# A change to a kernel

A Trainium2 kernel in raw Bass for eight cores. Each change is traced through the code before it is run; then its result is given, and at the end why.

## The inputs

From the reference program:

~~~python
D_MODEL = 1024
BATCH = 2
SEQ = 16384
DEPTH = 4
DEC_BATCH = 8
DEC_SEQ = 32
PAST_LEN = 4096
CHUNK = 64
D_MIX = D_MODEL
D_A = D_MIX // 2
N_A_HEADS = 4
A_HEAD_DIM = D_A // N_A_HEADS
GMLP_CHUNK = 128
D_B = D_MIX // 4
POOL_WINDOWS = (2, 4, 8, 16)
N_POOL_GROUPS = len(POOL_WINDOWS)
POOL_GROUP = D_B // N_POOL_GROUPS
POOL_HIST = max(POOL_WINDOWS) - 1
D_C = D_MIX - D_A - D_B
CONV_W = 3
CONV_HIST = CONV_W - 1
D_IN = 2 * D_A + D_B + 3 * D_C
D_FF = 11 * D_MODEL // 4
EPS = 1e-6
kernel_name = 'hybrid_stream_gmlp_pool_shortconv'
def setup_inputs(seed: int = 0) -> dict:
    key = jax.random.key(seed)
    ks = jax.random.split(key, 24)
    f32 = jnp.float32
    nrm = lambda k, s, sc: jax.random.normal(k, s, f32) * sc
    return {
        'x_prompt': nrm(ks[0], (BATCH, SEQ, D_MODEL), 1.0),
        'x_sample': nrm(ks[1], (DEC_BATCH, DEC_SEQ, D_MODEL), 1.0),
        'state_pool': nrm(ks[2], (DEPTH, DEC_BATCH, POOL_HIST, D_B), 1.0),
        'state_conv': nrm(ks[3], (DEPTH, DEC_BATCH, CONV_HIST, D_C), 1.0),
        'state_ffn_conv': nrm(ks[4], (DEPTH, DEC_BATCH, CONV_HIST, 2 * D_FF), 1.0),
        'norm1_g': 1.0 + nrm(ks[5], (DEPTH, D_MODEL), 0.02),
        'w_in': nrm(ks[6], (DEPTH, D_MODEL, D_IN), D_MODEL ** -0.5),
        'w_s': nrm(ks[7], (DEPTH, N_A_HEADS, GMLP_CHUNK, GMLP_CHUNK), 0.5 * GMLP_CHUNK ** -0.5),
        'b_s': 1.0 + nrm(ks[8], (DEPTH, N_A_HEADS, GMLP_CHUNK), 0.1),
        'w_pool': nrm(ks[9], (DEPTH, N_POOL_GROUPS, POOL_GROUP, POOL_GROUP), POOL_GROUP ** -0.5),
        'pool_scale': 1.0 + nrm(ks[10], (DEPTH, D_B), 0.1),
        'w_conv': nrm(ks[11], (DEPTH, CONV_W, D_C), CONV_W ** -0.5),
        'w_out': nrm(ks[12], (DEPTH, D_MIX, D_MODEL), D_MIX ** -0.5),
        'norm2_g': 1.0 + nrm(ks[13], (DEPTH, D_MODEL), 0.02),
        'w_up': nrm(ks[14], (DEPTH, D_MODEL, 2 * D_FF), D_MODEL ** -0.5),
        'w_fconv': nrm(ks[15], (DEPTH, CONV_W, 2 * D_FF), CONV_W ** -0.5),
        'b_fconv': nrm(ks[16], (DEPTH, 2 * D_FF), 0.02),
        'w_down': nrm(ks[17], (DEPTH, D_FF, D_MODEL), D_FF ** -0.5),
        'final_g': 1.0 + nrm(ks[18], (D_MODEL,), 0.02),
    }
~~~

## The kernel

This version passes the check below. Parts that the changes do not touch are left out, as marked.

~~~python
import numpy as np
import concourse.bass as bass
import concourse.mybir as mybir
from contextlib import ExitStack
# ... lines 5 to 10 stand in the diff
KC = 8
DEPTH = 4
DFF = 2816
NJ = 22
NCH = 44
EPS = 1e-6
SAMP = 32
MAIN = 4096
SHIFT = 18
HALO = 384
GAP = 2
PX = 14
NTOK = HALO + MAIN + SHIFT
NOUT = MAIN + SHIFT
TAIL0 = HALO + MAIN
NSLOT = 8
SLOT = KC * 256
SQW = 484
NF = 2
# ... lines 30 to 35 left out
O_PSC = O_FG + KC
# ... lines 37 to 44 left out
NCST = O_M01 + 2
class Tile:
    def __init__(self, idx, tok0, T, cut, last, out=None):
        self.idx = idx
        self.tok0 = tok0
        self.T = T
# ... lines 51 to 61 left out
        self.first = idx == 0
        self.last = last
# ... lines 64 to 67 left out
    def outs(self, l):
        return [(self.D[l], self.cut[l]), (self.cut[l], self.T)]
    def n1(self, l):
# ... lines 71 to 75 left out
def make_tiles():
    ts = [Tile(0, 0, 1024, (576, 640, 704, 704), False, out=(128, 256, 384, 384))]
# ... lines 78 to 84 stand in the diff
NBACK = 2
LEAD = NJ - NBACK
NSH = 5
DN_ORDER = [(m, gi) for gi in range(2) for m in range(2)] + [(m, gi) for m in range(2, NSH) for gi in range(2)] + \
# ... lines 89 to 95 stand in the diff
    mid = t.D[l] + half
    todo = [(j, [(a0, a1)], 0) for j in range(NFRONT)] + [(j, [(b0, b1)], 1) for j in range(NFRONT)]
    todo += [(j, [(a0, mid), (mid, b1)], 1) for j in range(NFRONT, LEAD)]
    todo += [(j, [(a0, a1)], 0) for j in range(LEAD, NJ)] + [(j, [(b0, b1)], 1) for j in range(LEAD, NJ)]
    out, at, had = [], 0, {}
    for p, (j, cols, ui) in enumerate(todo):
        if len(cols) == 2:
            at += at % 2
        fi, fh = at // 2 % NF, at % 2
        at += len(cols)
        spots = [(fi, fh + i) for i in range(len(cols))]
        before = [had[s] for s in spots if s in had]
        out.append((j, cols, ui, fi, fh, max(before) if before else None))
        for s in spots:
            had[s] = p
    return out
# ... lines 112 to 114 left out
        self.at = at
# ... lines 116 to 118 left out
class Line:
    def __init__(self, eng):
        self.eng = eng
        self.past = {}
        self.dma_start = eng.dma_start
    def wait_ge(self, sem, value):
        if self.past.get(sem.name, 0) < value:
            self.past[sem.name] = value
# ... lines 127 to 136 stand in the diff
    for _ in range(2):
        nc, counts = program(counts)
    return nc
def program(known):
    nc = bass.Bass("TRN2", target_bir_lowering=False)
    tiles = TILES
    TMAX = max(t.T for t in tiles)
    TW = max(t.T - t.base for t in tiles)
    T1 = max(t.T for t in tiles if t.idx % 2 == 1)
    NCHK = (TMAX + 127) // 128
    def din(name, shape):
        return nc.dram_tensor(name, list(shape), F32, kind="ExternalInput").ap()
    def dout(name, shape):
        return nc.dram_tensor(name, list(shape), F32, kind="ExternalOutput").ap()
# ... lines 151 to 160 left out
    sffn_d = din("sffn", [128, DEPTH * NCH, 2])
    w_in_d = din("w_in_r", [DEPTH, 6, 128, SLOT])
# ... lines 163 to 169 stand in the diff
    o_conv = dout("conv_o", [128, DEPTH, 2, 2, 2])
    o_ffn = dout("ffn_o", [128, DEPTH, NCH, 2, 2])
# ... lines 172 to 174 left out
    cst = sb("cst_t", [128, NCST], F32)
# ... lines 176 to 180 left out
    ring = sb("ring", [128, NSLOT, SLOT], BF16)
    xbuf = [sb("m_x0", [128, KC, TMAX], F32), sb("m_x1", [128, KC, T1], F32)]
# ... lines 183 to 191 left out
    fix = sb("fix", [128, DEPTH * NCH, 2], F32)
    class Carver:
# ... lines 194 to 197 left out
        def skip(self, shape, dt):
            esz = 4 if dt == F32 else 2
            self.off = (self.off + 31) // 32 * 32
            o = self.off
            self.off += int(np.prod(shape[1:])) * esz
            self.top = max(self.top, self.off)
            return (o, shape, dt)
        def view(self, spec):
            o, shape, dt = spec
            n = int(np.prod(shape[1:]))
# ... lines 208 to 214 stand in the diff
    cv = Carver()
    s_u = cv.skip([128, 4, TW], F32)
# ... lines 217 to 221 left out
    s_Q = cv.skip([128, 2, 2 + TW], F32)
    s_d = (s_Q[0], [128, 2, TW], BF16)
# ... lines 224 to 235 stand in the diff
    nq = [cv.t[:, nqo + i * SQW:nqo + (i + 1) * SQW] for i in range(6)]
# ... lines 237 to 257 left out
    ps = nc.alloc_psum_tensor("ps", [128, 8, 512], F32)
    def C(off, n=1):
        return cst[:, off:off + n]
    S = {}
    value = {}
    steps = {}
    def up(name, *step):
        value[name] = value.get(name, 0) + 1
        steps[(name,) + step] = value[name]
        return S[name], 1
    def up16(name, *step):
        value[name] = value.get(name, 0) + 16
        steps[(name,) + step] = value[name]
        return S[name], 16
# ... lines 272 to 281 stand in the diff
        if pos < P_U:
            return "pv", n, tiles[n // DEPTH].chunks(n % DEPTH)[-1][0] // 128
        if pos < P_GB:
            return "pu", n, 2 * (pos - P_U) + 1, 1
        if pos < P_OUT:
            return "pgate", n, 1, 1
        if pos < P_UP:
            return "pout", n, 1, 2 * (pos - P_OUT) + 1
# ... lines 290 to 297 stand in the diff
            return w_in_d[l, pos]
        if pos < P_U:
            return w_v_d[l, pos - P_V]
        if pos < P_OUT:
            return w_in_d[l, pos - 2]
        if pos < P_UP:
# ... lines 304 to 310 stand in the diff
    acc_at = {}
# ... lines 312 to 327 left out
        kind, n, i = nid
# ... lines 329 to 336 left out
        kind, n, i = nid
# ... lines 338 to 343 left out
    def scratch(nid, i):
        a, e_ = span(nid)
        return (nq if nid[0] == "n2" else yq)[i][:, 0:e_ - a]
    def total(nid):
        return scratch(nid, 2 if nid[0] == "n1" and nid[1] % DEPTH == 0 else nid[2])
    def dn_norm(n, gi):
# ... lines 350 to 355 stand in the diff
        nb = [0]
        def take(*step):
            b = nb[0] % 8
            nb[0] += 1
            if emptied[b] is not None:
                pe.wait_ge(*at(*emptied[b]))
            emptied[b] = step
            return b
        def ones(nid):
            n = span(nid)[1] - span(nid)[0]
            b = take("ln", *nid)
            bank_of["pn", nid] = b
            pe.wait_ge(*at("init", "ones"))
            pe.wait_ge(*at(*sum_step(nid)))
            eng.matmul(ps[:, b, 0:n], ones_b[:], accb[:, acc_at[nid], 0:n], start=True, stop=True).then_inc(*up("pn", *nid))
        def direct(nid, buf, off):
            n = span(nid)[1] - span(nid)[0]
            b = take("ln", *nid)
            bank_of["pn", nid] = b
            pe.wait_ge(*at("init", "ones"))
            pe.wait_ge(*at("dsa", *nid))
            if nid[2] == 0:
                pe.wait_ge(*at("dsv", *nid))
            for k in range(KC):
                mm = eng.matmul(ps[:, b, 0:n], ones_b[:], buf[:, k, off:off + n], start=k == 0, stop=k == KC - 1)
            mm.then_inc(*up("pn", *nid))
# ... lines 382 to 384 left out
        def mixer(t, l, n):
            T = t.T
# ... lines 387 to 521 left out
        def ffn(t, l, n):
            lag = up_lag(t, l)
            done = 0
            for p, (j, cols, ui, fi, fh, _) in enumerate(plan_of(t, l)):
# ... lines 526 to 528 left out
                for t_ in range(2):
# ... lines 530 to 532 left out
                    for i, (a, e_) in enumerate(cols):
# ... lines 534 to 544 left out
                        for k in range(KC):
                            if j == 0 and t_ == 0 and ui == 0 and k in (0, 4, 6):
                                pe.wait_ge(*at("h", "n2", n, 0, {0: 3, 4: 5, 6: 7}[k]))
# ... lines 548 to 561 stand in the diff
                    opened[m, gi] = take("xd", n, gi, m)
# ... lines 563 to 572 stand in the diff
            for g, (m, gi) in enumerate(DN_ORDER):
                if (m, gi) == (NSH + 1, 1):
                    ones(dn_norm(n, 0))
                if m == 0:
                    part(0, gi, 0, LEAD)
                    part(1, gi, 0, LEAD)
# ... lines 579 to 585 stand in the diff
                mixer(t, l, t.idx * DEPTH + l)
                ffn(t, l, t.idx * DEPTH + l)
        ones(("nf", len(tiles) - 1, 1))
    def scalar_program(eng):
# ... lines 590 to 604 stand in the diff
            square_at[nid, k] = si
            place = (nid[0] == "n2", si)
# ... lines 607 to 613 stand in the diff
            act.wait_ge(*at("pn", *nid))
            eng.activation(out=rstd[:, a:e_], in_=ps[:, bank_of["pn", nid], 0:e_ - a], func=AF.Ln, bias=C(O_EPS),
                           scale=1.0 / D).then_inc(*up("ln", *nid))
            act.wait_ge(*at("ln", *nid))
            eng.activation(out=rstd[:, a:e_], in_=rstd[:, a:e_], func=AF.Exp, scale=-0.5).then_inc(*up("rs", *nid))
        def direct(nid, buf, off, step):
            x = xbuf[0]
            a, e_ = span(nid)
            for k in range(0, KC, step):
                if k == 0:
                    act.wait_ge(*at(*{0: ("xa",), 2: ("xc",), 1: ("xe",)}[nid[2]]))
                if k == 4 and nid[2] == 0:
                    act.wait_ge(*at("xb"))
                sq = eng.activation(out=buf[:, k, off:off + e_ - a], in_=x[:, k, a:e_], func=AF.Square)
            sq.then_inc(*up("dsa", *nid))
        def mixer(t, l, n):
            T, F, Q0, M = t.T, t.F[l], t.Q[l], t.M[l]
# ... lines 631 to 637 stand in the diff
            eng.activation(out=P[:, :, F:F + 16], in_=phist[:, l, :, :], func=AF.Copy).then_inc(*up("hist", n, 0))
            eng.activation(out=Q[:, :, Q0:Q0 + 2], in_=qhist[:, l, :, :], func=AF.Copy).then_inc(*up("hist", n, 1))
# ... lines 640 to 642 left out
            def take_acc(gi, j):
                c0, c1 = (Q0, t.cin[l]) if gi == 0 else (t.cin[l], T)
# ... lines 645 to 730 left out
        def ffn(t, l, n):
            T = t.T
# ... lines 733 to 744 left out
            for p, (j, cols, ui, fi, fh, before) in enumerate(plan):
# ... lines 746 to 749 left out
                for t_ in range(2):
# ... lines 751 to 764 left out
                    eng.activation(out=fscr[t_][fi][:, fh:fh + np_, 0:w], in_=ps[:, b:b + np_, 2:w + 2], func=AF.Identity,
                                   bias=C(O_BF + l * NCH + c), scale=C(O_WF + (l * NCH + c) * 3 + 2)).then_inc(*up("ev", n, p, t_))
                if p:
                    gate(p - 1)
                if np_ == 2 and crossing:
# ... lines 770 to 775 stand in the diff
                act.wait_ge(*at("xd", n, gi, m))
# ... lines 777 to 784 stand in the diff
            for l in range(DEPTH):
# ... lines 786 to 788 left out
    def vector_program(eng):
        dve = Line(eng)
        def scale(nid, ka, kb):
            a, e_ = span(nid)
# ... lines 793 to 810 left out
        def finish_sum(nid):
            n = span(nid)[1] - span(nid)[0]
            pair, last = scratch(nid, square_at[nid, KC - 2]), scratch(nid, square_at[nid, KC - 1])
            dve.wait_ge(*at("sq", *nid, KC - 1))
            eng.tensor_tensor(out=pair, in0=pair, in1=last, op=ALU.add).then_inc(*up("pp", *nid))
            dve.wait_ge(*at("add", *nid, KC - 3))
            dve.wait_ge(*at("pp", *nid))
            eng.tensor_tensor(out=accb[:, acc_at[nid], 0:n], in0=total(nid), in1=pair, op=ALU.add).then_inc(*up("sumv", *nid))
# ... lines 819 to 828 left out
            eng.tensor_copy(out=bsh, in_=bsf).then_inc(*up("prep", "b0"))
            dve.wait_ge(*at("prep", "b0"))
            eng.tensor_tensor(out=bsr, in0=bsf, in1=bsh, op=ALU.subtract).then_inc(*up("prep", "b1"))
            dve.wait_ge(*at("prep", "b1"))
            eng.tensor_scalar(out=bsf, in0=bsh, scalar1=C(O_M01), scalar2=None, op0=ALU.mult).then_inc(*up("prep", "b2"))
# ... lines 834 to 840 left out
            eng.tensor_tensor(out=fix[:], in0=sffn, in1=wf[:, :, 0:1].broadcast_to([128, nn, 2]), op=ALU.mult).then_inc(*up("prep", "f0"))
            eng.tensor_tensor(out=ftmp, in0=sffn[:, :, 1:2], in1=wf[:, :, 1:2], op=ALU.mult).then_inc(*up("prep", "f1"))
            dve.wait_ge(*at("prep", "f1"))
            eng.tensor_tensor(out=fix[:, :, 0:1], in0=fix[:, :, 0:1], in1=ftmp, op=ALU.add).then_inc(*up("prep", "fix"))
# ... lines 845 to 849 left out
            def product(gi, j):
                c0, c1 = (Q0, t.cin[l]) if gi == 0 else (t.cin[l], T)
                dve.wait_ge(*at("acc", n, gi, j))
                dve.wait_ge(*at("pin", n, gi, 1, j))
                eng.tensor_tensor(out=Q[:, j, 2 + c0:2 + c1], in0=ps[:, bank_of["pin", n, gi, 1, j], 0:c1 - c0], in1=acc[:, j, c0:c1],
                                  op=ALU.mult).then_inc(*up("q", n, gi, j))
# ... lines 856 to 924 left out
        def ffn(t, l, n):
# ... lines 926 to 928 left out
            for p, (j, cols, ui, fi, fh, _) in enumerate(plan):
# ... lines 930 to 932 left out
                for t_ in range(2):
# ... lines 934 to 937 left out
                    eng.scalar_tensor_tensor(out=buf, in0=ps[:, b:b + np_, 1:w + 1], scalar=C(wo + 1), in1=buf, op0=ALU.mult,
                                             op1=ALU.add).then_inc(*up("tap", n, p, t_, 1))
# ... lines 940 to 945 stand in the diff
                    scale(dn_norm(n, 0), 0, KC)
                dve.wait_ge(*at("pdn", n, gi, m))
                eng.tensor_tensor(out=x[:, m, c0:c1], in0=ps[:, bank_of["pdn", n, gi, m], 0:c1 - c0], in1=x[:, m, c0:c1],
                                  op=ALU.add).then_inc(*up("xd", n, gi, m))
                if l == DEPTH - 1 and not t.last and g in (0, 2):
                    scale(("n1", n + 1, g // 2), 0, KC)
                if m == KC - 1:
                    finish_sum(dn_norm(n, gi))
                    if gi == 0 and t.first and l < DEPTH - 1 and t.V[l + 1] < HALO:
                        a0 = t.V[l + 1]
# ... lines 956 to 961 stand in the diff
        eng.memset(ones_b[:], 1.0).then_inc(*up("init", "ones"))
        nid = ("n1", 0, 0)
# ... lines 964 to 970 stand in the diff
        for t in tiles:
# ... lines 972 to 975 left out
        scale(("nf", len(tiles) - 1, 1), 0, KC)
# ... lines 977 to 990 stand in the diff
                pool.wait_ge(*at("sq", *nid, k))
                if k > 1:
                    pool.wait_ge(*at("add", *nid, k - 1))
                eng.tensor_tensor(out=s, in0=s, in1=scratch(nid, square_at[nid, k]), op=ALU.add).then_inc(*up("add", *nid, k))
        def mixer(t, l, n):
            F = t.F[l]
# ... lines 997 to 1019 left out
        def ffn(t, l, n):
            plan = plan_of(t, l)
            last = t.last
            crossing = [(("n1", n + 1, i), k) for i in range(2) for k in range(KC)] if l == DEPTH - 1 and not last else []
            def gate(p):
                j, cols, ui, fi, fh, _ = plan[p]
                np_, w = len(cols), cols[0][1] - cols[0][0]
                pool.wait_ge(*at("silu", n, p))
                pool.wait_ge(*at("tap", n, p, 1))
                if last and ui == 1:
                    pool.wait_ge(*at("fixed", n, p, 1))
# ... lines 1031 to 1040 stand in the diff
                    if k == KC - 1:
                        w1 = span(nid)[1] - span(nid)[0]
                        pair, end = scratch(nid, square_at[nid, KC - 2]), scratch(nid, square_at[nid, KC - 1])
                        pool.wait_ge(*at("sq", *nid, KC - 1))
                        eng.tensor_tensor(out=pair, in0=pair, in1=end, op=ALU.add).then_inc(*up("add", *nid, KC - 2))
                        pool.wait_ge(*at("add", *nid, KC - 2))
                        eng.tensor_tensor(out=accb[:, acc_at[nid], 0:w1], in0=total(nid), in1=pair, op=ALU.add).then_inc(*up("sump", *nid))
                if last and ui == 1:
                    a0 = t.T - SAMP - cols[-1][0]
                    for t_ in range(2):
                        buf = fscr[t_][fi][:, fh + np_ - 1, a0:a0 + 2]
                        pool.wait_ge(*at("prep", "fix"))
                        pool.wait_ge(*at("tap", n, p, t_))
                        eng.tensor_tensor(out=buf, in0=buf, in1=fix[:, l * NCH + t_ * NJ + j, :], op=ALU.add).then_inc(*up("fixed", n, p, t_))
# ... lines 1055 to 1067 stand in the diff
        eng.dma_start(out=wpool[:], in_=wpool_d).then_inc(*up16("wp"))
        for i in range(5, NSLOT):
            load(i)
        for t in tiles:
            org[0] = t.base
            for l in range(DEPTH):
                mixer(t, l, t.idx * DEPTH + l)
# ... lines 1075 to 1082 stand in the diff
            eng.dma_start(out=dst, in_=src).then_inc(*up16("st%d" % i, nst[0]))
            return "st%d" % i, nst[0]
        def load_x(t):
            x = xbuf[t.idx % 2]
# ... lines 1087 to 1092 stand in the diff
            c0, c1 = t.outs(DEPTH - 1)[gi]
            a, e_ = max(c0, HALO if t.first else 0), min(c1, t.nreal)
            o0 = t.tok0 + a - HALO
# ... lines 1096 to 1102 stand in the diff
        eng.dma_start(out=xbuf[0][:, 0:4, 96:ca], in_=xT[:, 0:4, 96:ca]).then_inc(*up16("xa"))
        eng.dma_start(out=cst[:], in_=cst_d).then_inc(*up16("cst"))
        eng.dma_start(out=xbuf[0][:, :, 0:96], in_=xT[:, :, 0:96]).then_inc(*up16("xc"))
        eng.dma_start(out=xbuf[0][:, :, ca:tiles[0].T], in_=xT[:, :, ca:tiles[0].T]).then_inc(*up16("xe",))
        for pos in (3, 4):
            sp.wait_ge(*at(*slot(0, pos)))
        for i_, (dst, src) in zip("abcdefgh", [
                (wsTf, wsT_d), (maskt, mask_d), (wsCf[0:LC], wsC_d), (maskC[0:LC], maskC_d), (bsf, bs2_d), (sffn, sffn_d),
                (pso[:, :, 1, :, :], spool_d), (qso[:, :, 1, :, :], sconv_d)]):
            eng.dma_start(out=dst, in_=src).then_inc(*up16("i" + i_))
        for t in tiles:
            for l in range(DEPTH):
# ... lines 1115 to 1128 stand in the diff
        eng.dma_start(out=o_pool, in_=pso[:]).then_inc(*up16("misc", 0))
        eng.dma_start(out=o_conv, in_=qso[:]).then_inc(*up16("misc", 1))
        sp.wait_ge(*at("ups", nlast, NCH - 1))
        eng.dma_start(out=o_ffn, in_=upst[:]).then_inc(*up16("misc", 2))
# ... lines 1133 to 1144 left out
        for nid in seq:
# ... lines 1146 to 1172 left out
def prep_shared(inp):
    f = lambda k: np.asarray(inp[k], np.float32)
    w_in, w_out, w_up, w_down = f("w_in"), f("w_out"), f("w_up"), f("w_down")
    sh = {}
    cols = [12, 13, 14, 15, 8, 9, 0, 1, 2, 3, 10, 11]
# ... lines 1178 to 1180 left out
    wv = w_in[:, :, 512:1024].reshape(DEPTH, 2, 4, 128, 512)
    sh["w_v_r"] = np.ascontiguousarray(wv.transpose(0, 1, 3, 2, 4)).reshape(DEPTH, 2, 128, 4 * 512)
    wo = w_out.reshape(DEPTH, KC, 128, 4, 2, 128)
    sh["w_out_r"] = np.ascontiguousarray(wo.transpose(0, 3, 2, 4, 1, 5)).reshape(DEPTH, 4, 128, SLOT)
# ... lines 1185 to 1192 stand in the diff
    mask = (k[:, None] <= k[None, :]).astype(np.float32)
    sh["mask"] = mask
# ... lines 1195 to 1212 left out
    wp = f("w_pool")
# ... lines 1214 to 1247 left out
    sh = prep_shared(inp)
    xp = np.asarray(inp["x_prompt"], np.float32)
    xs = np.asarray(inp["x_sample"], np.float32)
    sp = np.asarray(inp["state_pool"], np.float32)
# ... lines 1252 to 1298 left out
    outs = (y_prompt, y_sample, new_pool_p, new_conv_p, new_ffn_p, new_pool_s, new_conv_s, new_ffn_s, new_v_s)
    return tuple(np.ascontiguousarray(o, dtype=np.float32) for o in outs)
def kernel(**inputs):
    return run(inputs)
~~~

## The check

Each version is built for the chip and then run in the instruction-level simulator with its race detector on. The run must end, and the outputs must be finite and agree with the reference within bounds. A version can fail by a data race, a semaphore race, a deadlock, NaN or inf, wrong values, a read of memory that it has not written, or a refusal by the build. The simulator fills memory that was never written with NaN and refuses most reads of bytes that still belong to an earlier tile.

## Change 1, to the kernel above

~~~diff
--- before.py
+++ after.py
@@ -5,6 +5,7 @@
 from concourse.bass_utils import run_bass_kernel_spmd
 F32 = mybir.dt.float32
 BF16 = mybir.dt.bfloat16
+F16 = mybir.dt.float16
 ALU = mybir.AluOpType
 AF = mybir.ActivationFunctionType
 D = 1024
@@ -78,7 +79,7 @@
     for i in range(1, 4):
         ts.append(Tile(i, 1024 + 896 * (i - 1), 896, (448,) * DEPTH, False))
     t0 = 1024 + 896 * 3
-    ts.append(Tile(4, t0, NTOK - t0 + GAP + SAMP, (416,) * DEPTH, True))
+    ts.append(Tile(4, t0, NTOK - t0 + GAP + SAMP, (410,) * DEPTH, True))
     return ts
 TILES = make_tiles()
 NFRONT = 4
@@ -89,7 +90,22 @@
     [(m, gi) for gi in range(2) for m in range(NSH, KC)]
 OUT_KS = [0, 1, 2, 3, 6, 7, 4, 5]
 P_IN, P_V, P_U, P_GB, P_OUT, P_UP, P_DN = 0, 3, 5, 7, 8, 12, 34
-NPOS = 45
+NPAIR = NJ // 2
+BLK = NPAIR * 128
+A11, A12, A22, S1, S2, S3, S4, A21 = range(8)
+LEFT = {1: A11, 2: A12, 3: S4, 4: A22, 5: S1, 6: S2, 7: S3}
+DN_SEVEN = [(1, 0), (1, 1), (5, 0), (5, 1), (6, 0), (6, 1), (2, 0), (7, 0), (2, 1), (7, 1), (3, 0), (4, 0), (3, 1), (4, 1),
+            (1, 2), (1, 3), (6, 2), (6, 3), (2, 2), (7, 2), (2, 3), (7, 3), (4, 2), (4, 3), (5, 2), (5, 3), (3, 2), (3, 3)]
+def seven(n):
+    return n >= DEPTH and n % DEPTH < DEPTH - 1
+def npos(n):
+    return P_DN + (len(DN_SEVEN) if seven(n) else 2 * KC)
+FIRST = [0]
+for _n in range(5 * DEPTH):
+    FIRST.append(FIRST[-1] + npos(_n))
+WHERE = [(_n, _p) for _n in range(5 * DEPTH) for _p in range(npos(_n))]
+SUM_ORDER = {0: [0, 2, 1, 3, 4, 6, 5, 7], 1: [1, 3, 0, 2, 5, 7, 4, 6]}
+PREP = [(DEPTH // 4 + q // 7, q % 7 * 4, q // 4, q % 4) for q in range(4 * (DEPTH - 1))]
 def plan_of(t, l):
     (a0, a1), (b0, b1) = t.outs(l)
     half = (t.T - t.D[l]) // 2
@@ -127,10 +143,10 @@
             self.eng.wait_ge(sem, value)
 PE_SEMS = ["pin", "pv", "pu", "pmix", "pgate", "ppool", "pout", "pn", "pup", "pdn"]
 ACT_SEMS = ["hist", "keep", "acc", "p", "seed", "vt", "vf", "u", "qc", "saved", "yp", "sq", "ln", "rs", "ev", "ups", "silu",
-            "dsa"]
-DVE_SEMS = ["init", "dsv", "prep", "q", "conv", "dif", "ya", "yg", "xo", "xd", "pp", "sumv", "h", "tap", "fin", "flag"]
-POOL_SEMS = ["pool", "add", "sump", "hid", "fixed"]
-DMA_SEMS = ["ring%d" % i for i in range(NSLOT)] + ["cst", "wp", "xa", "xb", "xc", "xe", "xl0", "xl1", "vst", "misc"] + \
+            "dsa", "p1"]
+DVE_SEMS = ["init", "dsv", "prep", "q", "conv", "dif", "ya", "yg", "xo", "xd", "pp", "sumv", "h", "tap", "fin", "flag", "mixv", "blend", "xpart", "u2"]
+POOL_SEMS = ["pool", "add", "sump", "hid", "fixed", "mixp", "xu"]
+DMA_SEMS = ["ring%d" % i for i in range(NSLOT)] + ["fast%d" % i for i in range(NSLOT)] + ["cst", "wp", "xa", "xb", "xc", "xe", "xl0", "xl1", "vst", "misc", "raw", "put"] + \
     ["i" + c for c in "abcdefgh"] + ["st%d" % i for i in range(4)]
 def build():
     counts = {}
@@ -163,7 +179,8 @@
     w_v_d = din("w_v_r", [DEPTH, 2, 128, SLOT])
     w_out_d = din("w_out_r", [DEPTH, 4, 128, SLOT])
     w_up_d = din("w_up_r", [DEPTH, NJ, 128, SLOT])
-    w_dn_d = din("w_dn_r", [DEPTH, 11, 128, SLOT])
+    w_dn_d = din("w_dn_r", [DEPTH, KC, 2, 128, BLK])
+    seven_d = nc.dram_tensor("w_seven", [DEPTH - 1, KC // 2, 128, 7 * BLK], F16, kind="Internal").ap()
     yT_d = dout("yT", [128, KC, NOUT])
     ysT_d = dout("ysT", [128, KC, SAMP])
     o_pool = dout("pool_o", [128, DEPTH, 2, 2, 16])
@@ -208,7 +225,7 @@
             if dt == F32:
                 ap = self.t[:, o // 4:o // 4 + n]
             else:
-                ap = self.t[:].bitcast(BF16)[:, o // 2:o // 2 + n]
+                ap = self.t[:].bitcast(dt)[:, o // 2:o // 2 + n]
             if len(shape) == 3:
                 ap = ap.rearrange("p (a b) -> p a b", a=shape[1])
             return ap
@@ -224,12 +241,19 @@
     nqo = s_P[0] // 4
     assert nqo * 4 + 6 * SQW * 4 <= s_acc[0]
     cv.off = 0
-    s_hid = cv.skip([128, NJ, TW], BF16)
+    s_hid = cv.skip([128, NJ, TW], F16)
     s_f = [[cv.skip([128, 2, FW], F32) for _ in range(NF)] for _ in range(2)]
+    s_end = cv.skip([128, 3, 448], F16)
     ub = (cv.top + 63) // 64 * 64
     cv.t = sb("union", [128, ub // 4], F32)
     u_b, vt, P, A1, A2, acc, Q, d_b = [cv.view(s) for s in (s_u, s_vt, s_P, s_A1, s_A2, s_acc, s_Q, s_d)]
     hid_t = cv.view(s_hid)
+    first_sq = cv.view((s_hid[0], [128, KC, 512], BF16))
+    end_t = cv.view(s_end)
+    ring16 = ring[:].bitcast(F16)
+    sums_t = [xb[:].rearrange("p a b -> p (a b)").bitcast(F16)[:, 0:3 * (NPAIR - 1) * 448].rearrange(
+        "p (s i c) -> p s i c", s=3, i=NPAIR - 1) for xb in xbuf]
+    stage = xbuf[1][:].rearrange("p a b -> p (a b)").bitcast(F16)[:, 0:8 * BLK].rearrange("p (b c) -> p b c", b=8)
     org = [0]
     u_b, P, A1, A2, acc, Q, d_b, hid, ycat = [Cols(b_, org) for b_ in (u_b, P, A1, A2, acc, Q, d_b, hid_t, ycat_t)]
     fscr = [[cv.view(s) for s in row] for row in s_f]
@@ -272,10 +296,10 @@
     def at(name, *step):
         return S[name], known[(name,) + step] if known else 1
     def slot(n, pos):
-        i = n * NPOS + pos
-        return "ring%d" % (i % NSLOT), i
+        i = FIRST[n] + pos
+        return ("fast%d" if seven(n) and pos >= P_DN else "ring%d") % (i % NSLOT), i
     def wview(n, pos):
-        return ring[:, (n * NPOS + pos) % NSLOT, :]
+        return (ring16 if pos >= P_DN else ring)[:, (FIRST[n] + pos) % NSLOT, :]
     def freed_by(n, pos):
         if pos < P_V:
             return "pin", n, 1, pos, 1
@@ -290,8 +314,9 @@
         if pos < P_DN:
             pl = plan_of(tiles[n // DEPTH], n % DEPTH)
             return "pup", n, max(p for p, it in enumerate(pl) if it[0] == pos - P_UP), 1
-        m = next(m for m in range(KC) if m == KC - 1 or NJ * (m + 1) // 16 > pos - P_DN)
-        return "pdn", n, 1, m
+        if seven(n):
+            return ("pdn", n) + DN_SEVEN[pos - P_DN]
+        return "pdn", n, 1, (pos - P_DN) // 2
     def w_source(n, pos):
         l = n % DEPTH
         if pos < P_V:
@@ -304,7 +329,24 @@
             return w_out_d[l, pos - P_OUT]
         if pos < P_DN:
             return w_up_d[l, pos - P_UP]
-        return w_dn_d[l, pos - P_DN]
+        if seven(n):
+            c, q = DN_SEVEN[pos - P_DN]
+            return seven_d[l, q][:, LEFT[c] * BLK:(LEFT[c] + 1) * BLK]
+        return w_dn_d[l, (pos - P_DN) // 2, (pos - P_DN) % 2]
+    def w_place(n, pos):
+        return wview(n, pos)[:, 0:BLK] if pos >= P_DN else wview(n, pos)
+    def sums(t, i):
+        w = (t.T - t.D[0]) // 2
+        if i < NPAIR - 1:
+            return [sums_t[1 - t.idx % 2][:, s_, i, 0:w] for s_ in range(3)]
+        return [end_t[:, s_, 0:w] for s_ in range(3)]
+    def parts(t, i):
+        (a0, a1), (b0, b1) = t.outs(0)
+        return [hid[:, k, c0:c1] for k in (2 * i, 2 * i + 1) for c0, c1 in ((a0, a1), (b0, b1))]
+    def right(t, c, i):
+        b11, t1, b21, b22 = parts(t, i)
+        t2, t3, t4 = sums(t, i)
+        return {1: b11, 2: b21, 3: b22, 4: t4, 5: t1, 6: t2, 7: t3}[c]
     NLAY = len(tiles) * DEPTH
     bank_of = {}
     square_at = {}
@@ -350,6 +392,10 @@
         return ("n1", n + 1, gi) if n % DEPTH < DEPTH - 1 else ("nf", n // DEPTH, gi)
     def dn_cols(n, gi):
         return tiles[n // DEPTH].outs(n % DEPTH)[gi]
+    nst = [0]
+    held = {}
+    for t in tiles[:-1]:
+        held[t.idx] = [("st%d" % (2 * t.idx % 4 + gi), 2 * t.idx + gi + 1) for gi in range(2)]
     def tensor_program(eng):
         pe = Line(eng)
         emptied = [None] * 8
@@ -548,14 +594,17 @@
                             mm = eng.matmul(ps[:, b, 0:e_ - a + 2], wv[:, k, t_, :], h[:, k, a:e_ + 2], start=k == 0,
                                             stop=k == KC - 1)
                     mm.then_inc(*up("pup", n, p, t_))
-            wd = [wview(n, P_DN + c) for c in range(11)]
-            opened = {}
-            plan = plan_of(t, l)
             last_hid = {}
-            for p, (j, cols, ui, fi, fh, _) in enumerate(plan):
+            for p, (j, cols, ui, fi, fh, _) in enumerate(plan_of(t, l)):
                 last_hid[j, ui] = p
                 if len(cols) == 2:
                     last_hid[j, 0] = p
+            if seven(n):
+                down_seven(t, l, n, last_hid)
+            else:
+                down(t, l, n, last_hid)
+        def down(t, l, n, last_hid):
+            opened = {}
             def part(m, gi, ka, kb):
                 c0, c1 = dn_cols(n, gi)
                 if (m, gi) not in opened:
@@ -563,10 +612,10 @@
                     bank_of["pdn", n, gi, m] = opened[m, gi]
                 b = opened[m, gi]
                 for k in range(ka, kb):
-                    c = NJ * m + k
-                    pe.wait_ge(*at(*slot(n, P_DN + c // 16)))
+                    wv = wview(n, P_DN + 2 * m + k % 2)
+                    pe.wait_ge(*at(*slot(n, P_DN + 2 * m + k % 2)))
                     pe.wait_ge(*at("hid", n, last_hid[k, gi]))
-                    mm = eng.matmul(ps[:, b, 0:c1 - c0], wd[c // 16][:, c % 16 * 128:(c % 16 + 1) * 128], hid[:, k, c0:c1],
+                    mm = eng.matmul(ps[:, b, 0:c1 - c0], wv[:, k // 2 * 128:(k // 2 + 1) * 128], hid[:, k, c0:c1],
                                     start=k == 0, stop=k == NJ - 1)
                 if kb == NJ:
                     mm.then_inc(*up("pdn", n, gi, m))
@@ -579,7 +628,53 @@
                 part(m, gi, LEAD if m < 2 else 0, NJ)
                 if l == DEPTH - 1 and not t.last and g in (0, 2):
                     ones(("n1", n + 1, g // 2))
-        direct(("n1", 0, 0), hid_t, 0)
+        def down_seven(t, l, n, last_hid):
+            w = (t.T - t.D[l]) // 2
+            where = {}
+            def product(c, q, ia, ib):
+                if ia == 0 and c in (1, 5, 6, 7):
+                    where[c, q] = take(*{1: ("xd", n, q, 11), 5: ("xd", n, q, 12), 6: ("u2", n, q), 7: ("xd", n, q, 21)}[c])
+                elif c in (2, 3, 4):
+                    where[c, q] = where[{2: 1, 3: 5, 4: 7}[c], q]
+                b = where[c, q]
+                bank_of["pdn", n, c, q] = b
+                pe.wait_ge(*at(*slot(n, P_DN + DN_SEVEN.index((c, q)))))
+                wv = wview(n, P_DN + DN_SEVEN.index((c, q)))
+                if c == 2:
+                    pe.wait_ge(*at("p1", n, q))
+                if c == 3:
+                    pe.wait_ge(*at("xpart" if q < 2 else "xd", n, q, 22))
+                if c == 4:
+                    pe.wait_ge(*at("xd" if q < 2 else "xpart", n, q, 22))
+                for i in range(ia, ib):
+                    if c == 1:
+                        pe.wait_ge(*at("hid", n, last_hid[2 * i, 0]))
+                    elif c == 2:
+                        pe.wait_ge(*at("hid", n, last_hid[2 * i + 1, 0]))
+                    elif c == 3:
+                        pe.wait_ge(*at("hid", n, last_hid[2 * i + 1, 1]))
+                    elif c == 5:
+                        pe.wait_ge(*at("mixv" if i == NPAIR - 1 else "mixp", n, i, 1))
+                    elif c == 6:
+                        pe.wait_ge(*at("mixv", n, i, 2))
+                    elif c == 7:
+                        pe.wait_ge(*at("mixv" if i == NPAIR - 1 else "mixp", n, i, 3))
+                    else:
+                        pe.wait_ge(*at("mixv", n, i, 4))
+                    if (c, q, i) == (5, 3, 5):
+                        ones(dn_norm(n, 0))
+                    mm = eng.matmul(ps[:, b, 0:w], wv[:, i * 128:(i + 1) * 128], right(t, c, i), start=c in (1, 5, 6, 7) and i == 0,
+                                    stop=i == NPAIR - 1,
+                                    skip_group_check=c in (2, 3, 4))
+                if ib == NPAIR:
+                    mm.then_inc(*up("pdn", n, c, q))
+            for c, q in DN_SEVEN[:4]:
+                product(c, q, 0, NPAIR - 1)
+            for c, q in DN_SEVEN[:4]:
+                product(c, q, NPAIR - 1, NPAIR)
+            for c, q in DN_SEVEN[4:]:
+                product(c, q, 0, NPAIR)
+        direct(("n1", 0, 0), first_sq, 0)
         for t in tiles:
             org[0] = t.base
             for l in range(DEPTH):
@@ -590,15 +685,16 @@
         act = Line(eng)
         nsq = [0]
         emptied = {}
-        def square(nid, k):
+        def square(nid, k, m=None):
             x = xbuf[tile_of(nid).idx % 2]
             a, e_ = span(nid)
+            m = k if m is None else m
             if nid[0] == "n1" and nid[1] % DEPTH == 0:
                 act.wait_ge(*at("xl%d" % nid[2], nid[1] // DEPTH))
             if k == 0:
                 if sum_step(nid)[0] == "sump" and nid[2] == 1:
                     act.wait_ge(*at("sump", "n1", nid[1], 0))
-                eng.activation(out=total(nid), in_=x[:, k, a:e_], func=AF.Square).then_inc(*up("sq", *nid, k))
+                eng.activation(out=total(nid), in_=x[:, m, a:e_], func=AF.Square).then_inc(*up("sq", *nid, k))
                 return
             nsq[0] += 1
             si = (2 if nid[0] == "n2" else 3) + nsq[0] % 4
@@ -607,7 +703,7 @@
             if place in emptied:
                 act.wait_ge(*at(*emptied[place]))
             emptied[place] = ("add",) + nid + (k,) if k < KC - 2 else sum_step(nid)
-            eng.activation(out=scratch(nid, si), in_=x[:, k, a:e_], func=AF.Square).then_inc(*up("sq", *nid, k))
+            eng.activation(out=scratch(nid, si), in_=x[:, m, a:e_], func=AF.Square).then_inc(*up("sq", *nid, k))
         def root(nid):
             a, e_ = span(nid)
             act.wait_ge(*at("cst"))
@@ -631,7 +727,7 @@
             s0 = T - SAMP
             halves = t.halves(l)
             if n:
-                act.wait_ge(*at("pdn", n - 1, 1, KC - 1))
+                act.wait_ge(*at("pdn", n - 1, *((3, 3) if seven(n - 1) else (1, KC - 1))))
                 if not t.first:
                     act.wait_ge(*at("saved", n - DEPTH, 1))
             act.wait_ge(*at("init", "hist"))
@@ -770,6 +866,9 @@
                     square(*crossing.pop(0))
             gate(len(plan) - 1)
             eng.activation(out=dum[:], in_=C(O_EPS), func=AF.Ln)
+            if seven(n):
+                down_seven(t, l, n)
+                return
             for g, (m, gi) in enumerate(DN_ORDER):
                 if (m, gi) == (NSH + 1, 1):
                     root(dn_norm(n, 0))
@@ -777,8 +876,30 @@
                 if l == DEPTH - 1 and not t.last and g in (0, 2):
                     root(("n1", n + 1, g // 2))
                 square(dn_norm(n, gi), m)
+        def down_seven(t, l, n):
+            w = (t.T - t.D[l]) // 2
+            def first(q):
+                act.wait_ge(*at("pdn", n, 1, q))
+                eng.activation(out=fscr[0][0][:, q % 2, 0:w], in_=ps[:, bank_of["pdn", n, 1, q], 0:w], func=AF.Copy).then_inc(*up("p1", n, q))
+            def summed(gi, k):
+                m = SUM_ORDER[gi][k]
+                act.wait_ge(*at("xd", n, m // 2, 10 * (m % 2 + 1) + gi + 1))
+                square(dn_norm(n, gi), k, m)
+            for q in range(2):
+                first(q)
+            for gi, k in ((0, 0), (1, 0), (0, 1), (1, 1), (1, 2), (0, 2), (1, 3), (0, 3)):
+                summed(gi, k)
+            for q in range(2, 4):
+                act.wait_ge(*at("u2", n, q - 2))
+                first(q)
+            for k in range(4, KC):
+                summed(0, k)
+            summed(1, 4)
+            root(dn_norm(n, 0))
+            for k in range(5, KC):
+                summed(1, k)
         eng.dma_start(out=xbuf[0][:, 4:8, 96:tiles[0].cin[0]], in_=xT[:, 4:8, 96:tiles[0].cin[0]]).then_inc(*up16("xb"))
-        direct(("n1", 0, 0), hid_t, 0, 2)
+        direct(("n1", 0, 0), first_sq, 0, 2)
         root(("n1", 0, 0))
         for t in tiles:
             org[0] = t.base
@@ -940,6 +1061,19 @@
                     dve.wait_ge(*at("tap", n, p, t_, 1))
                     eng.scalar_tensor_tensor(out=buf, in0=ps[:, b:b + np_, 0:w], scalar=C(wo), in1=buf, op0=ALU.mult,
                                              op1=ALU.add).then_inc(*up("tap", n, p, t_))
+                for k, (l_, p_, lw, q) in enumerate(PREP):
+                    if t.first and (l, p) == (l_, p_ + 3):
+                        blend(k)
+                if seven(n) and p >= 2 * NFRONT + 3 and p % 2 and p < len(plan) - 1:
+                    i = (p - 3 - NFRONT) // 2
+                    if i == NFRONT // 2:
+                        for i_ in range(i):
+                            mix(t, n, i_)
+                    mix(t, n, i)
+            if seven(n):
+                mix_all(t, n, NPAIR - 1, len(plan) - 1)
+                down_seven(t, l, n, x)
+                return
             for g, (m, gi) in enumerate(DN_ORDER):
                 c0, c1 = dn_cols(n, gi)
                 if (m, gi) == (NSH + 1, 1):
@@ -956,6 +1090,75 @@
                         eng.tensor_scalar(out=x[:, :, a0:HALO], in0=x[:, :, a0:HALO], scalar1=C(O_FLAG), scalar2=None,
                                           op0=ALU.mult).then_inc(*up("flag", n))
                         dve.wait_ge(*at("flag", n))
+        def mix(t, n, i):
+            b11, t1, b21, b22 = parts(t, i)
+            t2, t3, t4 = sums(t, i)
+            dve.wait_ge(*at("mixp", n, i, 1))
+            eng.tensor_tensor(out=t2, in0=b22, in1=t1, op=ALU.subtract).then_inc(*up("mixv", n, i, 2))
+            dve.wait_ge(*at("mixv", n, i, 2))
+            eng.tensor_tensor(out=t4, in0=b21, in1=t2, op=ALU.subtract).then_inc(*up("mixv", n, i, 4))
+        def mix_all(t, n, i, p):
+            b11, t1, b21, b22 = parts(t, i)
+            t2, t3, t4 = sums(t, i)
+            dve.wait_ge(*at("hid", n, p))
+            eng.tensor_tensor(out=t3, in0=b22, in1=t1, op=ALU.subtract).then_inc(*up("mixv", n, i, 3))
+            dve.wait_ge(*at("mixv", n, i, 3))
+            eng.tensor_tensor(out=t1, in0=t1, in1=b11, op=ALU.subtract).then_inc(*up("mixv", n, i, 1))
+            dve.wait_ge(*at("mixv", n, i, 1))
+            eng.tensor_tensor(out=t2, in0=b22, in1=t1, op=ALU.subtract).then_inc(*up("mixv", n, i, 2))
+            dve.wait_ge(*at("mixv", n, i, 2))
+            eng.tensor_tensor(out=t4, in0=b21, in1=t2, op=ALU.subtract).then_inc(*up("mixv", n, i, 4))
+        def down_seven(t, l, n, x):
+            w = (t.T - t.D[l]) // 2
+            def grow(q, part, c, name="xd"):
+                m, gi = 2 * q + part // 10 - 1, part % 10 - 1
+                c0, c1 = dn_cols(n, gi)
+                dve.wait_ge(*at("pdn", n, c, q))
+                if part != 11 and not (part == 22 and c == 5 and q < 2):
+                    dve.wait_ge(*at("xu", n, q, part))
+                if part == 22 and name == "xd":
+                    dve.wait_ge(*at("xpart", n, q, 22))
+                eng.tensor_tensor(out=x[:, m, c0:c1], in0=ps[:, bank_of["pdn", n, c, q], 0:w], in1=x[:, m, c0:c1],
+                                  op=ALU.add).then_inc(*up(name, n, q, part))
+            def second(q):
+                dve.wait_ge(*at("p1", n, q))
+                dve.wait_ge(*at("pdn", n, 6, q))
+                if q > 1:
+                    dve.wait_ge(*at("xu", n, q - 2, 21))
+                eng.tensor_tensor(out=fscr[0][1][:, q % 2, 0:w], in0=ps[:, bank_of["pdn", n, 6, q], 0:w], in1=fscr[0][0][:, q % 2, 0:w],
+                                  op=ALU.add).then_inc(*up("u2", n, q))
+            for q in range(2):
+                grow(q, 22, 5, "xpart")
+            for q in range(2):
+                second(q)
+            for q in range(2):
+                grow(q, 11, 2)
+                grow(q, 22, 7)
+            for q in range(2):
+                grow(q, 12, 3)
+                grow(q, 21, 4)
+            for q in range(2, 4):
+                second(q)
+            for q in range(2, 4):
+                grow(q, 11, 2)
+                grow(q, 22, 7, "xpart")
+            for q in range(2, 4):
+                grow(q, 21, 4)
+            finish_sum(dn_norm(n, 0))
+            for q in range(2, 4):
+                grow(q, 22, 5)
+            scale(dn_norm(n, 0), 0, KC)
+            for q in range(2, 4):
+                grow(q, 12, 3)
+            finish_sum(dn_norm(n, 1))
+        def blend(k):
+            dve.wait_ge(*at("raw", k))
+            eng.tensor_tensor(out=stage[:, S1], in0=stage[:, A21], in1=stage[:, A22], op=ALU.add).then_inc(*up("blend", k, 1))
+            eng.tensor_tensor(out=stage[:, S3], in0=stage[:, A11], in1=stage[:, A21], op=ALU.subtract).then_inc(*up("blend", k, 3))
+            dve.wait_ge(*at("blend", k, 1))
+            eng.tensor_tensor(out=stage[:, S2], in0=stage[:, S1], in1=stage[:, A11], op=ALU.subtract).then_inc(*up("blend", k, 2))
+            dve.wait_ge(*at("blend", k, 2))
+            eng.tensor_tensor(out=stage[:, S4], in0=stage[:, A12], in1=stage[:, S2], op=ALU.subtract).then_inc(*up("blend", k, 4))
         eng.memset(phist[:], 0.0)
         eng.memset(qhist[:], 0.0)
         eng.memset(hhist[:], 0.0).then_inc(*up("init", "hist"))
@@ -964,7 +1167,7 @@
         a, e_ = span(nid)
         for k in range(1, KC, 2):
             dve.wait_ge(*at("xa" if k < 4 else "xb"))
-            ins = eng.tensor_tensor(out=hid_t[:, k, 0:e_ - a], in0=xbuf[0][:, k, a:e_], in1=xbuf[0][:, k, a:e_], op=ALU.mult)
+            ins = eng.tensor_tensor(out=first_sq[:, k, 0:e_ - a], in0=xbuf[0][:, k, a:e_], in1=xbuf[0][:, k, a:e_], op=ALU.mult)
         ins.then_inc(*up("dsv", *nid))
         dve.wait_ge(*at("cst"))
         scale(nid, 0, KC)
@@ -977,14 +1180,16 @@
     def gpsimd_program(eng):
         pool = Line(eng)
         def load(i):
-            n, pos = i // NPOS, i % NPOS
-            if n >= NLAY:
+            if i >= len(WHERE):
+                return
+            n, pos = WHERE[i]
+            if seven(n) and pos >= P_DN:
                 return
             if i >= NSLOT:
-                pool.wait_ge(*at(*freed_by((i - NSLOT) // NPOS, (i - NSLOT) % NPOS)))
-            eng.dma_start(out=wview(n, pos), in_=w_source(n, pos)).then_inc(*up16(*slot(n, pos)))
+                pool.wait_ge(*at(*freed_by(*WHERE[i - NSLOT])))
+            eng.dma_start(out=w_place(n, pos), in_=w_source(n, pos)).then_inc(*up16(*slot(n, pos)))
         def refill(n, pos):
-            load(n * NPOS + pos + NSLOT)
+            load(FIRST[n] + pos + NSLOT)
         def add(nid, k):
             s = total(nid)
             if 1 <= k < KC - 2:
@@ -1031,10 +1236,31 @@
                 eng.tensor_tensor(out=hid[:, j, cols[0][0]:cols[-1][1]].rearrange("p (a b) -> p a b", a=np_),
                                   in0=fscr[0][fi][:, fh:fh + np_, 0:w], in1=fscr[1][fi][:, fh:fh + np_, 0:w],
                                   op=ALU.mult).then_inc(*up("hid", n, p))
+            def mix(i):
+                b11, b12, b21, b22 = parts(t, i)
+                t2, t3, t4 = sums(t, i)
+                if i == 0 and l == 0:
+                    for st in held[t.idx - 1]:
+                        pool.wait_ge(*at(*st))
+                for p_ in range(len(plan)):
+                    if plan[p_][0] in (2 * i, 2 * i + 1):
+                        pool.wait_ge(*at("hid", n, p_))
+                eng.tensor_tensor(out=t3, in0=b22, in1=b12, op=ALU.subtract).then_inc(*up("mixp", n, i, 3))
+                pool.wait_ge(*at("mixp", n, i, 3))
+                eng.tensor_tensor(out=b12, in0=b12, in1=b11, op=ALU.subtract).then_inc(*up("mixp", n, i, 1))
             for p, (j, cols, ui, fi, fh, _) in enumerate(plan):
                 np_, w = len(cols), cols[0][1] - cols[0][0]
+                for k, (l_, p_, lw, q) in enumerate(PREP):
+                    if t.first and (l, p) == (l_, p_):
+                        fetch(k, lw, q)
                 if p:
                     gate(p - 1)
+                    if seven(n):
+                        if p == 2 * NFRONT:
+                            for i in range(NFRONT // 2):
+                                mix(i)
+                        elif p > 2 * NFRONT and plan[p - 1][0] % 2 and len(plan[p - 1][1]) == 2:
+                            mix(plan[p - 1][0] // 2)
                 if np_ == 2 and crossing:
                     nid, k = crossing.pop(0)
                     add(nid, k)
@@ -1055,13 +1281,42 @@
                 if ui == 1:
                     refill(n, P_UP + j)
             gate(len(plan) - 1)
-            gone = 0
+            if seven(n):
+                x = xbuf[t.idx % 2]
+                def spread(q, part):
+                    m, gi = 2 * q + part // 10 - 1, part % 10 - 1
+                    c0, c1 = dn_cols(n, gi)
+                    pool.wait_ge(*at("u2", n, q))
+                    if part == 22 and q < 2:
+                        pool.wait_ge(*at("xpart", n, q, 22))
+                    eng.tensor_tensor(out=x[:, m, c0:c1], in0=x[:, m, c0:c1], in1=fscr[0][1][:, q % 2, 0:c1 - c0],
+                                      op=ALU.add).then_inc(*up("xu", n, q, part))
+                for q0 in (0, 2):
+                    for q, part in ((q0, 22), (q0 + 1, 22), (q0, 12), (q0, 21), (q0 + 1, 12), (q0 + 1, 21)):
+                        spread(q, part)
+                    if q0 == 0:
+                        for pos in range(12):
+                            refill(n, P_DN + pos)
+                        for gi, k in ((0, 0), (1, 0), (0, 1), (1, 1), (1, 2), (0, 2), (1, 3), (0, 3)):
+                            add(dn_norm(n, gi), k)
+                for gi, k in ((0, 4), (0, 5), (0, 6), (0, 7), (1, 4), (1, 5), (1, 6), (1, 7)):
+                    add(dn_norm(n, gi), k)
+                for pos in range(12, len(DN_SEVEN)):
+                    refill(n, P_DN + pos)
+                return
             for g, (m, gi) in enumerate(DN_ORDER):
                 if gi == 1:
-                    while gone < (NJ * (m + 1) // 16 if m < KC - 1 else 11):
-                        refill(n, P_DN + gone)
-                        gone += 1
+                    refill(n, P_DN + 2 * m)
+                    refill(n, P_DN + 2 * m + 1)
                 add(dn_norm(n, gi), m)
+        def fetch(k, lw, q):
+            if k:
+                pool.wait_ge(*at("put", k - 1))
+            else:
+                pool.wait_ge(*at("prep", "fix"))
+            for b, m, par in ((A11, 2 * q, 0), (A12, 2 * q, 1), (A21, 2 * q + 1, 0), (A22, 2 * q + 1, 1)):
+                ins = eng.dma_start(out=stage[:, b], in_=w_dn_d[lw, m, par])
+                ins.then_inc(*up16("raw", k))
         pool.wait_ge(*at("xa"))
         for i in range(5):
             load(i)
@@ -1075,8 +1330,6 @@
                 ffn(t, l, t.idx * DEPTH + l)
     def sync_program(eng):
         sp = Line(eng)
-        nst = [0]
-        held = {}
         def store(dst, src):
             i = nst[0] % 4
             nst[0] += 1
@@ -1087,6 +1340,8 @@
             for i, (c0, c1) in enumerate([(0, t.cin[0]), (t.cin[0], t.T)]):
                 for st in held.get(t.idx - 2, []):
                     sp.wait_ge(*at(*st))
+                if t.idx > 1:
+                    sp.wait_ge(*at("pdn", (t.idx - 1) * DEPTH + DEPTH - 2, 3, 3))
                 eng.dma_start(out=x[:, :, c0:c1], in_=xT[:, :, t.tok0 + c0:t.tok0 + c1]).then_inc(*up16("xl%d" % i, t.idx))
         def save_y(t, gi):
             x = xbuf[t.idx % 2]
@@ -1096,7 +1351,7 @@
             step = 2 if t.last and gi == 1 else KC
             for k in range(0, KC, step):
                 sp.wait_ge(*at("fin", "nf", t.idx, gi, k + step - 1))
-                held.setdefault(t.idx, []).append(store(yT_d[:, k:k + step, o0:o0 + e_ - a], x[:, k:k + step, a:e_]))
+                store(yT_d[:, k:k + step, o0:o0 + e_ - a], x[:, k:k + step, a:e_])
                 if t.last and gi == 1:
                     store(ysT_d[:, k:k + step, :], x[:, k:k + step, t.T - SAMP:t.T])
         ca = tiles[0].cin[0]
@@ -1115,14 +1370,24 @@
                 n = t.idx * DEPTH + l
                 if l == 0 and t.idx:
                     save_y(tiles[t.idx - 1], 1)
-                if l == 2 and not t.last:
+                if l == DEPTH - 1 and not t.last:
                     if t.first:
-                        sp.wait_ge(*at("prep", "fix"))
+                        sp.wait_ge(*at("put", len(PREP) - 1))
                     load_x(tiles[t.idx + 1])
                 if t.last:
                     sp.wait_ge(*at("vf", n))
                     eng.dma_start(out=o_v[:, l, :], in_=vf[t.T - t.chunks(l)[-1][0] - SAMP:t.T - t.chunks(l)[-1][0], :]).then_inc(
                         *up16("vst", l))
+                for k, (l_, p_, lw, q) in enumerate(PREP):
+                    if t.first and l_ == l:
+                        sp.wait_ge(*at("blend", k, 3))
+                        sp.wait_ge(*at("blend", k, 4))
+                        eng.dma_start(out=seven_d[lw, q], in_=stage[:, 0:7].rearrange("p b c -> p (b c)")).then_inc(*up16("put", k))
+                if seven(n):
+                    sp.wait_ge(*at("put", len(PREP) - 1))
+                    for pos in range(P_DN, npos(n)):
+                        sp.wait_ge(*at(*freed_by(*WHERE[FIRST[n] + pos - NSLOT])))
+                        eng.dma_start(out=w_place(n, pos), in_=w_source(n, pos)).then_inc(*up16(*slot(n, pos)))
             save_y(t, 0)
         nlast = NLAY - 1
         sp.wait_ge(*at("saved", nlast, 1))
@@ -1185,8 +1450,8 @@
     wu = w_up.reshape(DEPTH, KC, 128, 2, NJ, 128)
     sh["w_up_r"] = np.ascontiguousarray(wu.transpose(0, 4, 2, 1, 3, 5)).reshape(DEPTH, NJ, 128, KC * 256)
     wd = w_down.reshape(DEPTH, NJ, 128, 8, 128)
-    wd = wd.transpose(0, 3, 1, 2, 4).reshape(DEPTH, 11, 16, 128, 128)
-    sh["w_dn_r"] = np.ascontiguousarray(wd.transpose(0, 1, 3, 2, 4)).reshape(DEPTH, 11, 128, SLOT)
+    wd = wd.reshape(DEPTH, NJ // 2, 2, 128, KC, 128).transpose(0, 4, 2, 3, 1, 5)
+    sh["w_dn_r"] = np.ascontiguousarray(wd).reshape(DEPTH, KC, 2, 128, BLK)
     wst = np.ascontiguousarray(f("w_s").transpose(3, 0, 1, 2)).reshape(128, DEPTH * 4, 128)
     sh["wsT"] = wst
     k = np.arange(128)
~~~

### Trace

1. The diff, in order.
 - Adds F16; last tile's cut 416 → 410.
 - Replaces 11 down-weight positions by 16, or by 28 when `seven(n)` holds (tiles 1-4, layers 0-2). Adds `FIRST`/`WHERE`, `SUM_ORDER`, `PREP`.
 - New semaphores `p1`, `mixv`, `blend`, `xpart`, `u2`, `mixp`, `xu`, `fast0..7`, `raw`, `put`.
 - `hid` becomes F16. Adds `end_t` in the union, `sums_t` in the other x buffer, `stage` in `xbuf[1]`, internal DRAM `w_seven`.
 - New PE, ACT and DVE `down_seven`, with Pool's part inline in `ffn`; `mix`, `blend`, `fetch`.
 - Moves `load_x` from layer 2 to 3; SP loads the fast weights; `held` is precomputed; host layout of `w_dn_r` changes.

2. Sizes. T of the last tile: NTOK = 384+4096+18 = 4498, t0 = 3712, 786+34 = 820, so the halves are 410 and 410. The other later tiles are 448 and 448. `stage` takes 8·1408·2 = 22528 bytes of 8·896·4 = 28672. `sums_t` takes 3·10·448·2 = 26880 bytes, also inside. `s_end` adds 2688 bytes behind `s_f`.

3. Algebra. LEFT gives P1=A11·B11, P2=A12·B21, P3=S4·B22, P4=A22·t4, P5=S1·T1, P6=S2·T2, P7=S3·T3. t1=b12−b11, t2=b22−t1, t3=b22−b12, t4=b21−t2. U2=P1+P6. C11=P1+P2; C12=U2+P5+P3; C21=U2+P7+P4; C22=U2+P5+P7. With t4 negated against the usual T4, the plus on P4 is right. In `mix_all`, t3 is taken before t1 is overwritten. Host blocks [m, parity] match A11 = chunk 2q even and A21 = chunk 2q+1 even.

4. Weight preparation. k=0 is fetched at layer 1, p=0 and blended at p=3; k=6 at p=24 and 27 (28 plan entries); k=11 at layer 2, p=16. Is `raw` short, with four DMAs? `ins.then_inc` is inside the loop, so 64 is added and the recorded value is the last. Fetch k+1 waits for `put` k, and `put` waits for `blend` 3 and 4, the latter behind 1 and 2. Fetch 0 waits for `prep fix`, the same step that used to guard `xbuf[1]`. `load_x` of tile 1 waits for the last `put`. Casting DMAs go out from Pool, which the Trainium skill requires.

5. Ring. Position 34 of a seven layer sits behind position 26, and SP waits `freed_by` of that; position 61 behind 53. Pool's `load` skips these, and refills 20..27 load the next layer's 0..7 behind `pdn`. `fast` and `ring` have separate issuers and counts. DRAM reads follow the wait on the last `put`.

6. x buffer as scratch. `held[t]`: tile 1 gives ("st2",3),("st3",4); `store` with nst 2 and 3 gives the same. Pool's first `mix(0)` waits both, and DVE follows through `mixp`. `load_x(t+1)` waits `pdn` (layer 2, 3,3), the last product in DN_SEVEN, behind (4,3), the last reader of the sums. Closed.

7. PE banks. Takes run (1,0),(1,1),(5,0),(5,1),(6,0),(6,1),(7,0),(7,1): eight banks. (1,2) then waits `xd` q0 11, (6,2) `xd` q0 12, (7,2) `u2` 0, (5,2) `xd` q0 21. Accumulation with start False on P1's bank waits `p1`; (3,q) waits the reader of P5; (4,q) the reader of P7, swapped by name for q≥2, as DVE swaps. `has_written` on P1's bank stays set until the next first matmul in that bank, so P2 adds. `ones` at (5,3,5) takes (1,2)'s bank behind `xd` 2 11. No collision appears.

8. Progress. For q 0 and 1 DVE does `xpart`, `second`, 11 and 22, then 12 and 21; Pool spreads need `u2` first, part 22 also `xpart`, and precede its adds. ACT's square order equals Pool's add order. `finish_sum` of half 0 needs only parts 11 and 21, available before (5,3). ACT's (1,4) needs `xd` 2 22, from (5,2), before `root` needs `ones`. No cycle is seen.

9. x updates. Part 22, q=0: `xpart`, `xu`, `xd` in a chain. q=2: `xu`, then `xpart`, then `xd`. Parts 12 and 21 wait `xu`. Ordered. Are U2 reads still open when the mixer reuses the union after `pdn` (3,3)? PE (3,3) waits `xd` 3 22, which DVE issues after `xu` 3 21, the last spread. Closed.

10. Scratch `fscr[0][0]` for P1. ACT `first(q)` writes `fscr[0][0][:, q % 2, 0:w]` after only `pdn` (1,q). Who last reads it? Run `plan_of`: eight singles make at=8; sixteen pairs make at=40; then p=24 (j=20, half 0) fi=0, fh=0; p=25 (j=21, half 0) fi=0, fh=1; p=26 and 27 use fi=1. So Pool's `gate(24)` reads fscr[0][0][:,0] and `gate(25)` reads fscr[0][0][:,1].

11. q=0: PE's last piece of (1,0), i=10, waits `hid` at `last_hid[20, 0]` = 24, so `gate(24)` is done. q=1: (1,1) waits the same 24, not 25. Could another wait cover `gate(25)`? PE's i=0..9 pieces of (5,0),(5,1) wait `mixp` up to i=9, issued at Pool p=24 after `gate(23)`. The takes of (1,0)..(5,1) wait steps of the preceding `pup` readers, DVE taps, which wait on no `hid`. DVE's last in-loop `mix` at p=25 is i=9. The wait for `hid` 27 is in `mix_all`, reached by PE only at (5,0) i=10, after `pdn` (1,1) has fired.

12. Could ACT itself have waited? Its slot reuse value `before` for p=27 is the pair at p=23, for p=25 it is p=22. `gate(27)` in ACT is the silu, printed only by the semaphore it feeds; its body is left out, but the printed reuse plan gives no need for `hid` 25 there. After it come `dum` and `first`. So no printed line orders ACT's `first(1)` write after Pool's read of `fscr[0][0][:,1]` in `gate(25)`.

13. Is the overlap real in time? PE runs forty matmuls before i=10, which may give Pool time; but PE then resumes on `hid` 24 at the earliest, while `gate(25)` is the next Pool tensor op. The Trainium skill says engines run in parallel and synchronise only through semaphores, so a finish by chance is not an order. The U2 buffer `fscr[0][1]` is safe: (6,q) waits `mixv` of i=10, behind `hid` 27.

14. Weighing. Algebra, ring, banks, DRAM and x scratch close. The one open place is `first(1)` against `gate(25)`, first at n=4. It needs a happens-before detector or tight timing to show; a hidden ACT wait could cover it. The forecast is a data race on `fscr[0][0][:,1]`.

Verdict before the run: it fails with a data race (chance of passing: 36 in 100).

### Result

The version failed with a data race.

~~~text
RaceCondition: Single-core race (core 0)
WRITE(union) without proper synchronization with prior op READ(union) which is Pool instruction #569, but this WRITE is only synchronized with Pool instructions through #568.
Prior Instruction I-52361 :  PL TensorTensor out=[dt.float16@union_set+19488:[[30304, 128], [1, 448]]] in=[dt.float32@union_set+10692:[[15152, 128], [1, 448]], dt.float32@union_set+12628:[[15152, 128], [1, 448]]] op=AluOpType.mult  update:S[hid]++1
Current Instruction I-35771 : ACT Activation out=[dt.float32@union_set+10692:[[15152, 128], [1, 448]]] in=[dt.float32@ps_set+512:[[4096, 128], [1, 448]], 0, 1, 0] func=ActivationFunctionType.Copy  update:S[p1]++1
~~~

## Trying a fix

Steps 10 to 13 found it: the prior read, Pool instruction #569 at byte offset 10692, is `gate(25)` reading `fscr[0][0][:,1]`. The current write, ACT's Copy into 10692 with `S[p1]++1`, is `first(1)`. ACT is ordered only through Pool #568.

~~~diff
--- before.py
+++ after.py
@@ -886,4 +886,5 @@
                 act.wait_ge(*at("xd", n, m // 2, 10 * (m % 2 + 1) + gi + 1))
                 square(dn_norm(n, gi), k, m)
+            act.wait_ge(*at("hid", n, len(plan_of(t, l)) - 1))
             for q in range(2):
                 first(q)
~~~

The last `hid` step, 27, comes after every gate, so both P1 copies follow all reads of `fscr[0][0]`. `gate(27)` needs ACT's silu, already issued, and DVE's taps, neither of which waits for `p1`; no cycle arises. Copies 2 and 3 already wait for `u2`, and `fscr[0][1]` is behind `mix_all`. The remaining risk is a later fault hidden by this first race, in the reordered sums, the x-buffer handover or the fp16 values. Chance of passing: 76 in 100.

The patched version passed the check.

The run confirms the cure in the simulator; the patched version was not run on a chip. It orders more than needed: `first(0)` is already behind entry 24 and `first(1)` needs only 25, yet both wait for 27. That gives up their overlap with `gate(26)` and `gate(27)`. "byte offset 10692" is false: rows of 15152 float32 and 30304 float16 show that offsets count elements. No other printed place needs mending.

## Why change 1 failed

The rule comes from the Trainium skill: engines run in parallel and synchronise only through semaphores, so a write into scratch that another engine still reads needs a wait chain that reaches the last reader's own step or a later compute or drain step of that engine. A chip could be harmed: Pool could multiply P1 values into `hid` (not run). In the passing kernel, ACT's down loop writes no `fscr`; the `ev` writes are planned around the `before` entry.

The trace in hindsight. The forecast was right, by the right cause. Steps 10 and 11 decided it. One phrase in step 10 is too wide: "after only `pdn` (1,q)" is false for q 2 and 3, where ACT first waits for `u2` of q−2; it holds for q 0 and 1.

The counts recheck: 28 entries, at=40 before p=24, fi=0 for p=24 and 25, forty matmuls before i=10.

Step 11's remark on the takes of (1,0) to (5,1) and step 12's on ACT's silu rested on left-out lines. The result settles step 14's doubt that "a hidden ACT wait could cover it" for the layer that was hit: none does there. The message does not say which layer was hit first. The patched version passed, so no second fault was hidden behind this race from the check.

To carry over. When scratch of one phase is reused in the next by another engine, find the last reader of each half and check that the writer's wait chain reaches that reader's own step or a later compute or drain step of the same engine, not only the step before it.
